# A change to a kernel

A Trainium2 kernel in Tile. Each change is traced through the code before it is run; then its result is given, and at the end why.

## The inputs

From the reference program:

~~~python
D_MODEL = 1024
BATCH = 1
SEQ = 1024
DEPTH = 1
N_MEM = 256
MIX_WIDTH = D_MODEL
POOL_WIDTH = MIX_WIDTH // 2
POOL_GROUPS = 4
POOL_GROUP_DIM = POOL_WIDTH // POOL_GROUPS
POOL_WINDOWS = (2, 4, 8, 16)
GLA_VALUE_WIDTH = MIX_WIDTH - POOL_WIDTH
GLA_KEY_WIDTH = GLA_VALUE_WIDTH // 2
GLA_HEADS = 4
GLA_DK = GLA_KEY_WIDTH // GLA_HEADS
GLA_DV = GLA_VALUE_WIDTH // GLA_HEADS
GLA_GATE_RANK = 16
GLA_GATE_NORMALIZER = 16.0
GLA_CHUNK = 64
OFF_Q = POOL_WIDTH
OFF_K = OFF_Q + GLA_KEY_WIDTH
OFF_V = OFF_K + GLA_KEY_WIDTH
OFF_G = OFF_V + GLA_VALUE_WIDTH
OFF_R = OFF_G + GLA_GATE_RANK
IN_PROJ_WIDTH = OFF_R + GLA_VALUE_WIDTH
XATTN_HEADS = 4
XATTN_HEAD_DIM = D_MODEL // XATTN_HEADS
D_FF = 2816
CONV_WIDTH = 3
EPS = 1e-6
kernel_name = 'hybrid_pool_gla_memxattn_convffn'
_drawn_inputs = setup_inputs
def setup_inputs(seed: int = 0) -> dict:
    key = jax.random.key(seed)
    ks = jax.random.split(key, 24)
    f32 = jnp.float32
    L = DEPTH
    def nrm(k, shape, scale):
        return jax.random.normal(k, shape, f32) * scale
    def gain(k, shape):
        return 1.0 + 0.05 * jax.random.normal(k, shape, f32)
    return {
        'x': jax.random.normal(ks[0], (BATCH, SEQ, D_MODEL), f32),
        'mem': jax.random.normal(ks[1], (BATCH, N_MEM, D_MODEL), f32),
        'norm_mix_w': gain(ks[2], (L, D_MODEL)),
        'w_in': nrm(ks[3], (L, D_MODEL, IN_PROJ_WIDTH), D_MODEL ** -0.5),
        'pool_w': nrm(ks[4], (L, POOL_GROUPS, POOL_GROUP_DIM, POOL_GROUP_DIM), POOL_GROUP_DIM ** -0.5),
        'pool_scale': 0.5 + 0.05 * jax.random.normal(ks[5], (L, POOL_WIDTH), f32),
        'gk_w2': nrm(ks[6], (L, GLA_GATE_RANK, GLA_KEY_WIDTH), GLA_GATE_RANK ** -0.5),
        'gk_b': nrm(ks[7], (L, GLA_KEY_WIDTH), 0.1),
        'gla_norm_w': gain(ks[8], (L, GLA_DV)),
        'w_out': nrm(ks[9], (L, MIX_WIDTH, D_MODEL), MIX_WIDTH ** -0.5),
        'norm_xattn_w': gain(ks[10], (L, D_MODEL)),
        'norm_mem_w': gain(ks[11], (L, D_MODEL)),
        'xattn_wq': nrm(ks[12], (L, D_MODEL, D_MODEL), D_MODEL ** -0.5),
        'xattn_wkv': nrm(ks[13], (L, D_MODEL, 2 * D_MODEL), D_MODEL ** -0.5),
        'xattn_wo': nrm(ks[14], (L, D_MODEL, D_MODEL), D_MODEL ** -0.5),
        'norm_ffn_w': gain(ks[15], (L, D_MODEL)),
        'ffn_w_up': nrm(ks[16], (L, D_MODEL, 2 * D_FF), D_MODEL ** -0.5),
        'ffn_conv_w': nrm(ks[17], (L, CONV_WIDTH, 2 * D_FF), CONV_WIDTH ** -0.5),
        'ffn_conv_b': nrm(ks[18], (L, 2 * D_FF), 0.01),
        'ffn_w_down': nrm(ks[19], (L, D_FF, D_MODEL), D_FF ** -0.5),
        'norm_final_w': gain(ks[20], (D_MODEL,)),
    }
def setup_inputs(seed=0):
    import zlib
    import numpy as np
    out = dict(_drawn_inputs(seed))
    spreads = {}
    factors = {'gk_b': 3.033,
     'norm_xattn_w': 8.0,
     'norm_mem_w': 7.453,
     'ffn_conv_b': 48.639,
     'norm_ffn_w': 8.0}
    for name, (base, spread) in spreads.items():
        noise = np.random.default_rng([zlib.crc32(name.encode()), seed]).standard_normal(out[name].shape)
        drawn = base * np.exp(spread * noise) if base else spread * noise
        out[name] = __import__('jax').numpy.asarray(drawn.astype(out[name].dtype))
    for name, factor in factors.items():
        out[name] = (out[name] * factor).astype(out[name].dtype)
    return out
~~~

## The kernel

This version passes the check below.

~~~python
from contextlib import ExitStack
import concourse.bass as bass
import concourse.tile as tile
from concourse import mybir
from concourse.masks import make_identity
from concourse._compat import with_exitstack
F32 = mybir.dt.float32
F32R = mybir.dt.float32r
AF = mybir.ActivationFunctionType
ALU = mybir.AluOpType
AX = mybir.AxisListType
PSUM = bass.MemoryType.PSUM
P = 128
T = 1024
D = 1024
KT = D // P
TB = 512
NB = T // TB
M = 256
DFF = 2816
NF = DFF // P
EPS = 1e-6
WINDOWS = (2, 4, 8, 16)
HALO = 16
OFF_Q, OFF_K, OFF_V, OFF_R = 512, 768, 1024, 1552
class Pair:
    def __init__(self, hi, lo):
        self.hi, self.lo = hi, lo
    def __getitem__(self, idx):
        return Pair(self.hi[idx], self.lo[idx])
@with_exitstack
def hybrid_layer(ctx: ExitStack, tc: tile.TileContext, x, mem, norm_mix_w, w_in, pool_w, pool_scale,
                 gk_w2, gk_b, gla_norm_w, w_out, norm_xattn_w, norm_mem_w, wq, wkv, wo,
                 norm_ffn_w, w_up, conv_w, conv_b, w_down, norm_final_w, out):
    nc = tc.nc
    const = ctx.enter_context(tc.tile_pool(name="const", bufs=1))
    big = ctx.enter_context(tc.tile_pool(name="big", bufs=40))
    wts = ctx.enter_context(tc.tile_pool(name="wts", bufs=4))
    tmp = ctx.enter_context(tc.tile_pool(name="tmp", bufs=6))
    small = ctx.enter_context(tc.tile_pool(name="small", bufs=8))
    first = ExitStack()
    mixc = first.enter_context(tc.tile_pool(name="mixc", bufs=1))
    psA = first.enter_context(tc.tile_pool(name="psA", bufs=5, space=PSUM))
    psB = first.enter_context(tc.tile_pool(name="psB", bufs=3, space=PSUM))
    uid = [0]
    def nm(s):
        uid[0] += 1
        return f"{s}{uid[0]}"
    def f4(*shape):
        return big.tile([P, *shape], F32, tag="big", name=nm("f"))
    def r4(*shape):
        return big.tile([P, *shape], F32R, tag="big", name=nm("r"))
    def t2(n=528):
        return tmp.tile([P, n], F32, tag="tmp", name=nm("t"))
    def sc(n):
        return small.tile([P, n], F32, tag="small", name=nm("s"))
    def bankA():
        return psA.tile([P, 512], F32, tag="psA", name=nm("pa"))
    def bankB():
        return psB.tile([P, 512], F32, tag="psB", name=nm("pb"))
    def mm3(ps, l, r, start, stop):
        nc.tensor.matmul(ps, l.hi, r.hi, start=start, stop=False)
        nc.tensor.matmul(ps, l.hi, r.lo, start=False, stop=False)
        nc.tensor.matmul(ps, l.lo, r.hi, start=False, stop=stop)
    def split(dst, src, scale=None):
        if scale is None:
            nc.scalar.activation(dst.hi, src, AF.Copy)
            nc.vector.tensor_tensor(dst.lo, src, dst.hi.bitcast(F32), ALU.subtract)
        else:
            nc.scalar.activation(dst.hi, src, AF.Copy, scale=scale)
            nc.vector.scalar_tensor_tensor(dst.lo, src, scale, dst.hi.bitcast(F32), ALU.mult, ALU.subtract)
    def cols(src, c0):
        return chunk((src[:, c0:c0 + P].rearrange("(k p) c -> p k c", p=P), KT, P))
    def rows(src, k0, nk, c0, n):
        return chunk((src[k0 * P:(k0 + nk) * P, c0:c0 + n].rearrange("(k p) c -> p k c", p=P), nk, n))
    def wunit(src, a, b):
        w = Pair(wts.tile([P, a, b], F32R, tag="whi", name=nm("wh")),
                 wts.tile([P, a, b], F32R, tag="wlo", name=nm("wl")))
        ia = nc.scalar.activation(w.hi, src, AF.Copy)
        ib = nc.vector.tensor_tensor(w.lo, src, w.hi.bitcast(F32), ALU.subtract)
        if starting:
            tc.keep_in_program_order(ia)
            tc.keep_in_program_order(ib)
        return w
    def chunk(spec):
        src, a, b = spec
        raw = []
        def unit(half):
            if half == 0:
                raw.append(wts.tile([P, a, b], F32, tag="wraw", bufs=2, name=nm("wr")))
                dma(raw[0], src)
            return wunit(raw[0][:, half * (a // 2):(half + 1) * (a // 2), :], a // 2, b)
        return [lambda: unit(0), lambda: unit(1)]
    class Stream:
        AHEAD = 2
        def __init__(self):
            self.make, self.units, self.pos = [], [], 0
        def load(self, upto):
            while len(self.units) < min(upto, len(self.make)):
                self.units.append(self.make[len(self.units)]())
        def take(self, ahead=AHEAD):
            self.load(self.pos + 1 + ahead)
            w, self.units[self.pos] = self.units[self.pos], None
            self.pos += 1
            return w
    ws = Stream()
    starting = [True]
    class Job:
        def __init__(self, specs, gen):
            self.specs, self.gen, self.done, self.open = specs, gen, False, False
    plan = []
    def job(specs, gen):
        j = Job(specs, gen)
        for c in specs:
            ws.make.extend(c)
        plan.append(j)
        return j
    def step():
        if not plan or not plan[0].open:
            return None
        j = plan[0]
        if not hasattr(j.gen, "__next__"):
            j.gen = j.gen()
        for cost in j.gen:
            return cost
        j.done = True
        plan.pop(0)
        return 0.0
    def fill(us):
        while us > 0:
            c = step()
            if c is None:
                return
            us -= c
    def finish(j):
        while not j.done:
            plan[0].open = True
            step()
    def weave(chain):
        for us in chain:
            fill(us)
    def proj_feat(ps, h, n=TB):
        for k in range(KT):
            if k % 4 == 0:
                w = ws.take()
            mm3(ps, w[:, k % 4, :], h.k(k), k == 0, k == KT - 1)
            yield n * 3 / 2400
    def proj_tok(banks, feat, nk, step_k, n):
        for kc in range(0, nk, step_k // 2):
            w = ws.take()
            for i, ps in enumerate(banks):
                for kk in range(step_k // 2):
                    a = feat.k(kc + kk)
                    mm3(ps, a[:, i * P:(i + 1) * P], w[:, kk, :], kc + kk == 0, kc + kk == nk - 1)
                    yield n * 3 / 2400
    class Feat:
        def __init__(self, n, nk=KT):
            self.per = 1024 // n
            self.hi = [r4(self.per, n) for _ in range(nk // self.per)]
            self.lo = [r4(self.per, n) for _ in range(nk // self.per)]
        def k(self, k):
            return Pair(self.hi[k // self.per][:, k % self.per, :], self.lo[k // self.per][:, k % self.per, :])
        def put(self, k0, nk, c0, n, src, scale=None):
            for j in range(0, nk, self.per):
                m = min(self.per, nk)
                t, o = (k0 + j) // self.per, (k0 + j) % self.per
                split(Pair(self.hi[t][:, o:o + m, c0:c0 + n], self.lo[t][:, o:o + m, c0:c0 + n]),
                      src[:, j:j + m, :], scale)
    class Parts:
        def __init__(self):
            self.parts = []
        def k(self, k):
            return self.parts[k // 2].k(k % 2)
    ident = const.tile([P, P], F32, name="ident")
    make_identity(nc, ident)
    halfneg = const.tile([P, 4], F32, name="halfneg")
    nc.gpsimd.memset(halfneg, -0.5)
    def dma(dst, src):
        ins = nc.sync.dma_start(out=dst, in_=src)
        if starting:
            tc.keep_in_program_order(ins)
    def bcast_row(src, q=nc.gpsimd):
        w = f4(D)
        ins = q.dma_start(out=w, in_=src.partition_broadcast(P))
        if starting:
            tc.keep_in_program_order(ins)
        return w
    def load_x(t):
        xt = f4(D)
        dma(xt, x[t * P:(t + 1) * P, :])
        return xt
    def normed(xt, wb):
        y = f4(D)
        ss = sc(1)
        nc.scalar.activation(y, xt, AF.Square, accum_out=ss)
        nc.gpsimd.tensor_scalar(ss, ss, 1.0 / D, EPS, ALU.mult, ALU.add)
        rs = sc(1)
        nc.gpsimd.tensor_tensor(rs, ss, halfneg[:, 0:1], ALU.pow)
        nc.vector.scalar_tensor_tensor(y, xt, rs, wb, ALU.mult, ALU.mult)
        return y
    def put_T(xn, feat, c0):
        for q in range(2):
            ps = bankB()
            for j in range(4):
                nc.tensor.transpose(ps[:, j * P:(j + 1) * P], xn[:, (4 * q + j) * P:(4 * q + j + 1) * P], ident)
            feat.put(4 * q, 4, c0, P, ps.rearrange("p (k c) -> p k c", k=4))
    def norm_feat(tiles, wb, feat):
        ahead = normed(tiles[0](), wb)
        yield 3.0
        for i in range(len(tiles)):
            xn = ahead
            if i + 1 < len(tiles):
                ahead = normed(tiles[i + 1](), wb)
            put_T(xn, feat, i * P)
            yield 2.5
    hmix = [None, None]
    vv, gl, kf, qf, rr, mixs = ([None, None] for _ in range(6))
    def vg_job(b):
        def gen():
            v = vv[b] = [f4(2, 512), f4(2, 512)]
            g = gl[b] = t2(64).rearrange("p (t c) -> p t c", t=4)
            for half in range(2):
                banks = [bankA() for _ in range(4)]
                yield from proj_tok([ps[:, 0:264] for ps in banks], hmix[b], KT, 4, 264)
                for i, ps in enumerate(banks):
                    vt = v[i // 2][:, i % 2, :]
                    if half == 0:
                        nc.scalar.activation(vt[:, 0:264], ps[:, 0:264], AF.Copy)
                    else:
                        nc.vector.tensor_copy(g[:, i, :], ps[:, 248:264])
                        nc.scalar.activation(vt[:, 264:512], ps[:, 0:248], AF.Copy)
        return job([rows(w_in, kc, 4, OFF_V + half * 264, 264) for half in range(2) for kc in (0, 4)], gen)
    def feat_job(src, c0, nf, h, evac, n=TB):
        def gen():
            for f in range(nf):
                ps = bankA()
                yield from proj_feat(ps[:, 0:n], h(), n)
                evac(f, ps[:, 0:n])
        return job([cols(src, c0 + f * P) for f in range(nf)], gen)
    def kq_job(b, off, dst):
        def evac(f, ps):
            if f == 0:
                dst[b] = f4(2, TB)
            nc.scalar.activation(dst[b][:, f, :], ps, AF.Copy)
        return feat_job(w_in, off, 2, lambda: hmix[b], evac)
    def r_job(b):
        def evac(f, ps):
            if f == 0:
                rr[b] = [f4(2, TB), f4(2, TB)]
            nc.scalar.activation(rr[b][f // 2][:, f % 2, :], ps, AF.Copy)
        return feat_job(w_in, OFF_R, 4, lambda: hmix[b], evac)
    def pool_mm(b, g, pooled):
        ps = bankB()
        nc.tensor.matmul(ps, poolw[:, g, :], pooled[:, 0:TB], start=True, stop=True)
        split(mixs[b].k(g), ps, pscale(g))
    def pool_job(b):
        def gen():
            pend = None
            for g, w in enumerate(WINDOWS):
                ps = bankA()
                yield from proj_feat(ps, hmix[b])
                pt = t2()
                nc.vector.tensor_copy(pt[:, 0:HALO], phalo[:, g, :])
                nc.scalar.activation(pt[:, HALO:], ps, AF.Copy)
                if b + 1 < NB:
                    nc.vector.tensor_copy(phalo[:, g, :], pt[:, TB:])
                s, o = pt, 0
                for j in range(g + 1):
                    d = 1 << j
                    o += d
                    s2 = t2()
                    nc.vector.tensor_tensor(s2[:, o:], s[:, o:], s[:, o - d:TB + HALO - d], ALU.add)
                    s = s2
                pooled = s2 = t2()
                nc.vector.scalar_tensor_tensor(pooled[:, 0:TB], s[:, HALO:], 1.0 / w, pt[:, HALO:], ALU.mult,
                                               ALU.subtract)
                if b == 0:
                    nc.vector.tensor_tensor(pooled[:, 0:w], s[:, HALO:HALO + w], invcnt[:, 0:w], ALU.mult)
                    nc.vector.tensor_tensor(pooled[:, 0:w], pooled[:, 0:w], pt[:, HALO:HALO + w], ALU.subtract)
                if pend:
                    pool_mm(*pend)
                    yield 0.9
                pend = (b, g, pooled)
            yield from spare(5.0)
            pool_mm(*pend)
        return job([cols(w_in, g * P) for g in range(4)], gen)
    def spare(us):
        return
        yield
    xres = [None] * 8
    def tok_job(src, feat, b, c0, n, reload=False):
        sk = 1024 // n
        def gen():
            banks = [bankA() for _ in range(4)]
            yield from proj_tok([ps[:, 0:n] for ps in banks], feat(), KT, sk, n)
            if reload:
                for i in range(4):
                    xres[4 * b + i] = load_x(4 * b + i)
            for i in range(4):
                xr = xres[4 * b + i][:, c0:c0 + n]
                nc.vector.tensor_tensor(xr, banks[i][:, 0:n], xr, ALU.add)
        return job([rows(src, kc, sk, c0, n) for kc in range(0, KT, sk)], gen)
    mem_t = Pair(None, None)
    att = {}
    def kmem_evac(f, ps):
        if f == 0:
            att["K"] = Feat(M)
        att["K"].put(f, 1, 0, M, ps.unsqueeze(1))
    def vmem_gen():
        V = att["V"] = [Pair(r4(D), r4(D)) for _ in range(2)]
        for half in range(2):
            banks = [bankA() for _ in range(2)]
            yield from proj_tok(banks, att["m"], KT, 2, 512)
            for i in range(2):
                split(V[i][:, half * 512:(half + 1) * 512], banks[i])
    hx, oo = [None, None], [None, None]
    def q_job(b, hd):
        def evac(f, ps):
            if f == 0:
                att["q", b, hd] = Feat(TB, 2)
            att["q", b, hd].put(f, 1, 0, TB, ps.unsqueeze(1), 0.0625)
        return feat_job(wq, hd * 256, 2, lambda: hx[b], evac)
    J = {}
    J["km"] = feat_job(wkv, 0, 8, lambda: att["m"], kmem_evac, M)
    J["vm"] = job([rows(wkv, kc, 2, D + half * 512, 512) for half in range(2) for kc in range(0, KT, 2)], vmem_gen)
    for b in range(NB):
        J["vg", b] = vg_job(b)
        J["k", b] = kq_job(b, OFF_K, kf)
        J["q", b] = kq_job(b, OFF_Q, qf)
        J["r", b] = r_job(b)
        J["p", b] = pool_job(b)
        for c0 in (0, 512):
            J["wout", b, c0] = tok_job(w_out, lambda b=b: mixs[b], b, c0, 512, c0 == 0)
    for hd in range(4):
        J["xq", 0, hd] = q_job(0, hd)
    for hd in range(4):
        J["xq", 1, hd] = q_job(1, hd)
        J["wo", 0, hd] = tok_job(wo, lambda: oo[0], 0, hd * 256, 256)
    for c0 in (0, 512):
        J["wo", 1, c0] = tok_job(wo, lambda: oo[1], 1, c0, 512)
    def allow(*keys):
        for k in keys:
            J[k].open = True
    def load_m(i):
        mt = f4(D)
        dma(mt, mem[i * P:(i + 1) * P, :])
        return mt
    mts = [load_m(0)]
    wb_mem = bcast_row(norm_mem_w, nc.sync)
    mts.append(load_m(1))
    att["m"] = Feat(M)
    xn = [normed(mts[i], wb_mem) for i in range(2)]
    ws.load(2)
    put_T(xn[0], att["m"], 0)
    put_T(xn[1], att["m"], P)
    xts = [load_x(i) for i in range(2)]
    wb_mix = bcast_row(norm_mix_w, nc.sync)
    xts += [load_x(i) for i in range(2, 4)]
    hmix[0] = Feat(TB)
    rows_a = f4(P)
    rows_b = f4(P)
    nc.gpsimd.dma_start(out=rows_a[0:88, :], in_=conv_w[0:2, :].rearrange("w (f p) -> (w f) p", p=P))
    nc.gpsimd.dma_start(out=rows_b[0:44, :], in_=conv_w[2, :].rearrange("(f p) -> f p", p=P))
    nc.gpsimd.dma_start(out=rows_b[44:88, :], in_=conv_b.rearrange("(f p) -> f p", p=P))
    nc.gpsimd.dma_start(out=rows_b[88:92, :], in_=pool_scale.rearrange("(f p) -> f p", p=P))
    nc.gpsimd.dma_start(out=rows_b[92:93, :], in_=gla_norm_w.rearrange("(f p) -> f p", p=P))
    gkw = mixc.tile([17, 256], F32, name="gkw")
    nc.gpsimd.dma_start(out=gkw[0:16, :], in_=gk_w2)
    nc.gpsimd.dma_start(out=gkw[16:17, :], in_=gk_b.rearrange("(o c) -> o c", o=1))
    poolw = mixc.tile([P, 4, P], F32, name="poolw")
    nc.gpsimd.dma_start(out=poolw, in_=pool_w.rearrange("g c d -> c g d"))
    tm = mixc.tile([P, 130], F32, name="tm")
    nc.gpsimd.memset(tm, 0.0)
    nc.gpsimd.memset(tm[0:64, 0:64], -0.0625)
    nc.gpsimd.memset(tm[64:128, 64:128], 0.0625)
    nc.gpsimd.memset(tm[0:64, 128:129], 0.0625)
    nc.gpsimd.memset(tm[64:128, 129:130], 0.0625)
    nc.gpsimd.affine_select(out=tm[0:64, 0:64], in_=tm[0:64, 0:64], pattern=[[-1, 64]], compare_op=ALU.is_gt,
                            fill=0.0, base=0, channel_multiplier=1)
    nc.gpsimd.affine_select(out=tm[64:128, 64:128], in_=tm[64:128, 64:128], pattern=[[1, 64]],
                            compare_op=ALU.is_ge, fill=0.0, base=0, channel_multiplier=-1)
    invcnt = mixc.tile([P, 16], F32, name="invcnt")
    for t in range(16):
        nc.gpsimd.memset(invcnt[:, t:t + 1], 1.0 / (t + 1))
    glT = mixc.tile([17, TB], F32, name="glT")
    nc.gpsimd.memset(glT, 1.0)
    qbd = mixc.tile([P, 2, 2, P], F32, name="qbd")
    nc.gpsimd.memset(qbd, 0.0)
    state = mixc.tile([P, 2, P], F32, name="state")
    phalo = mixc.tile([P, 4, HALO], F32, name="phalo")
    nc.gpsimd.memset(phalo, 0.0)
    vec = const.tile([P, 181], F32, name="vec")
    def make_vec():
        ps = bankB()
        nc.tensor.transpose(ps[:, 0:88], rows_a[0:88, :], ident[0:88, 0:88])
        nc.tensor.transpose(ps[:, 88:181], rows_b[0:93, :], ident[0:93, 0:93])
        nc.vector.tensor_copy(vec, ps[:, 0:181])
    def cw(j, f):
        return vec[:, j * 44 + f:j * 44 + f + 1]
    def cb(f):
        return vec[:, 132 + f:133 + f]
    def pscale(g):
        return vec[:, 176 + g:177 + g]
    gnw = vec[:, 180:181]
    def gla(b):
        lg = f4(4, 256)
        ps = bankB()
        for i in range(4):
            nc.tensor.transpose(ps[0:16, i * P:(i + 1) * P], gl[b][:, i, :], ident)
        nc.vector.tensor_copy(glT[0:16, :], ps[0:16, :])
        yield 1.0
        zs = []
        for j in range(2):
            ps = bankB()
            for i in range(2):
                c = 2 * j + i
                nc.tensor.matmul(ps[:, i * 256:(i + 1) * 256], glT[:, c * P:(c + 1) * P], gkw, start=True, stop=True)
            a = t2(512)
            nc.scalar.activation(a, ps, AF.Abs)
            zs.append((ps, a))
        for ps, a in zs:
            nc.scalar.activation(a, a, AF.Exp, scale=-1.0)
        for ps, a in zs:
            nc.scalar.activation(a, a, AF.Ln, bias=1.0)
        for j, (ps, a) in enumerate(zs):
            nc.vector.scalar_tensor_tensor(lg[:, 2 * j:2 * j + 2, :].rearrange("p t c -> p (t c)"), ps, 0.0, a,
                                           ALU.min, ALU.subtract)
        yield 5.0
        v, k, q = vv[b], kf[b], qf[b]
        pend = None
        for c in range(4):
            first = b == 0 and c == 0
            cs = slice(c * P, (c + 1) * P)
            vc = v[c // 2][:, c % 2, :]
            ps = bankB()
            gm = ps[:, 0:260].rearrange("p (h i) -> p h i", h=2)
            for hp in range(2):
                nc.tensor.matmul(gm[:, hp, :], lg[:, c, hp * P:(hp + 1) * P], tm, start=True, stop=True)
            e1 = t2(260).rearrange("p (h i) -> p h i", h=2)
            nc.scalar.activation(e1, gm, AF.Exp)
            kk = t2(512)
            ks = kk[:, 0:256].rearrange("p (h i) -> p h i", h=2)
            kt = kk[:, 256:512]
            nc.scalar.activation(ks, gm[:, :, 0:P], AF.Exp, scale=-1.0)
            qs = qbd
            for hh in range(2):
                ps_ = slice(64 * hh, 64 * hh + 64)
                nc.vector.scalar_tensor_tensor(qs[ps_, :, hh, :], q[ps_, :, cs], 0.125, e1[ps_, :, 0:P],
                                               ALU.mult, ALU.mult)
            nc.vector.tensor_tensor(ks, ks, k[:, :, cs], ALU.mult)
            if not first:
                for hp in range(2):
                    nc.vector.tensor_scalar(state[:, hp, :], state[:, hp, :], e1[:, hp, P:P + 1], None, ALU.mult)
            if pend:
                pend()
            yield 3.0
            ps = bankB()
            for hp in range(2):
                nc.tensor.matmul(ps[:, hp * 256:(hp + 1) * 256], ks[:, hp, :],
                                 qs[:, hp, :, :].rearrange("p h i -> p (h i)"), start=True, stop=True)
            st = t2(512)
            nc.scalar.activation(st, ps, AF.Copy)
            st3 = st.rearrange("p (h i) -> p h i", h=4)
            nc.gpsimd.affine_select(out=st3, in_=st3, pattern=[[0, 4], [1, P]], compare_op=ALU.is_ge, fill=0.0,
                                    base=0, channel_multiplier=-1)
            ps = bankB()
            for hp in range(2):
                nc.tensor.transpose(ps[:, hp * P:(hp + 1) * P], ks[:, hp, :], ident)
            nc.scalar.activation(kt, ps[:, 0:256], AF.Copy)
            yield 2.5
            po = bankB()
            for h in range(4):
                hp, hh = h // 2, h % 2
                o = po[:, h * P:(h + 1) * P]
                nc.tensor.matmul(o, st3[:, h, :], vc[:, h * P:(h + 1) * P], start=True, stop=first)
                if not first:
                    nc.tensor.matmul(o, qs[:, hp, hh, :], state[:, hp, :], start=False, stop=True)
            if not (b == NB - 1 and c == 3):
                ps = bankB()
                kv = ps.rearrange("p (h e) -> p h e", h=2)
                for hp in range(2):
                    nc.tensor.matmul(kv[:, hp, :], kt[:, hp * P:(hp + 1) * P], vc[:, hp * 256:(hp + 1) * 256],
                                     start=True, stop=True)
                for hh in range(2):
                    ps_ = slice(64 * hh, 64 * hh + 64)
                    kvd = kv[ps_, :, hh * P:(hh + 1) * P]
                    if first:
                        nc.vector.tensor_copy(state[ps_, :, :], kvd)
                    else:
                        nc.vector.tensor_tensor(state[ps_, :, :], kvd, state[ps_, :, :], ALU.add)
                for hp in range(2):
                    nc.vector.tensor_scalar(state[:, hp, :], state[:, hp, :], e1[:, hp, P + 1:P + 2], None, ALU.mult)
            on = t2(512)
            on3 = on.rearrange("p (h e) -> p h e", h=4)
            po3 = po.rearrange("p (h e) -> p h e", h=4)
            nc.scalar.activation(on, po, AF.Square)
            ss = sc(4)
            nc.vector.tensor_reduce(ss, on3, AX.X, ALU.add)
            nc.gpsimd.tensor_scalar(ss, ss, 1.0 / P, EPS, ALU.mult, ALU.add)
            rs = sc(4)
            nc.gpsimd.tensor_tensor(rs, ss, halfneg, ALU.pow)
            nc.vector.tensor_tensor(on3, po3, rs.unsqueeze(2).broadcast_to([P, 4, P]), ALU.mult)
            def close(on3=on3, c=c, cs=cs):
                finish(J["r", b])
                if c == 0:
                    for t in rr[b]:
                        nc.scalar.activation(t, t, AF.Silu)
                ps = bankB()
                for h in range(4):
                    nc.tensor.transpose(ps[:, h * P:(h + 1) * P], on3[:, h, :], ident)
                ps3 = ps.rearrange("p (h e) -> p h e", h=4)
                m = t2(512).rearrange("p (h e) -> p h e", h=4)
                for j in range(2):
                    nc.vector.scalar_tensor_tensor(m[:, 2 * j:2 * j + 2, :], ps3[:, 2 * j:2 * j + 2, :], gnw,
                                                   rr[b][j][:, :, cs], ALU.mult, ALU.mult)
                mixs[b].put(4, 4, c * P, P, m)
            pend = close
            yield 2.0
        yield 2.0
        pend()
    starting.clear()
    allow("km", "vm")
    weave(norm_feat([lambda i=i: xts[i] for i in range(4)], wb_mix, hmix[0]))
    make_vec()
    finish(J["vm"])
    mixs[0] = Feat(TB)
    finish(J["q", 0])
    allow(("r", 0), ("p", 0))
    weave(gla(0))
    finish(J["p", 0])
    allow(("wout", 0, 0), ("wout", 0, 512))
    hmix[1] = Feat(TB)
    weave(norm_feat([lambda i=i: load_x(4 + i) for i in range(4)], wb_mix, hmix[1]))
    finish(J["q", 1])
    mixs[1] = Feat(TB)
    allow(("r", 1), ("p", 1))
    wb_x = bcast_row(norm_xattn_w)
    weave(gla(1))
    finish(J["p", 1])
    allow(("wout", 1, 0), ("wout", 1, 512))
    hx[0] = Feat(TB)
    weave(norm_feat([lambda i=i: xres[i] for i in range(4)], wb_x, hx[0]))
    def attend(b, hd):
        q, K, V = att["q", b, hd], att["K"], att["V"]
        if hd == 0:
            oo[b] = Parts()
        pT = Feat(TB, 2)
        prs = []
        for i in range(2):
            ps = bankB()
            for t in range(2):
                ts_ = slice((2 * i + t) * P, (2 * i + t + 1) * P)
                for kk in range(2):
                    mm3(ps[:, t * M:(t + 1) * M], q.k(kk)[:, ts_], K.k(2 * hd + kk), kk == 0, kk == 1)
            ps3 = ps.rearrange("p (t m) -> p t m", t=2)
            mx = sc(2)
            nc.vector.tensor_reduce(mx, ps3, AX.X, ALU.max, negate=True)
            pr = t2(512)
            sm = sc(2)
            for t in range(2):
                nc.scalar.activation(pr[:, t * M:(t + 1) * M], ps3[:, t, :], AF.Exp,
                                     bias=mx[:, t:t + 1], accum_out=sm[:, t:t + 1])
            rc = sc(2)
            nc.vector.reciprocal(rc, sm)
            for t in range(2):
                nc.vector.tensor_scalar(pr[:, t * M:(t + 1) * M], pr[:, t * M:(t + 1) * M],
                                        rc[:, t:t + 1], None, ALU.mult)
            prs.append(pr)
            yield 1.0 + i
        for i in range(2):
            ps = bankB()
            for mc in range(2):
                for t in range(2):
                    nc.tensor.transpose(ps[:, (2 * mc + t) * P:(2 * mc + t + 1) * P],
                                        prs[i][:, t * M + mc * P:t * M + (mc + 1) * P], ident)
            pT.put(0, 2, 2 * i * P, 2 * P, ps.rearrange("p (j t) -> p j t", j=2))
            yield 1.0 + i
        o = Feat(TB, 2)
        oo[b].parts.append(o)
        for e in range(2):
            f = 2 * hd + e
            ps = bankA()
            for mc in range(2):
                mm3(ps, V[mc][:, f * P:(f + 1) * P], pT.k(mc), mc == 0, mc == 1)
            o.put(e, 1, 0, TB, ps.unsqueeze(1))
    finish(J["wout", 1, 512])
    allow(("xq", 0, 0))
    hx[1] = Feat(TB)
    weave(norm_feat([lambda i=i: xres[4 + i] for i in range(4)], wb_x, hx[1]))
    finish(J["xq", 0, 0])
    for hd in range(4):
        nxt = ("xq", 0, hd + 1) if hd < 3 else ("xq", 1, 0)
        allow(nxt)
        weave(attend(0, hd))
        finish(J[nxt])
    for hd in range(4):
        finish(J["xq", 1, hd])
        allow(("wo", 0, hd))
        weave(attend(1, hd))
    finish(J["wo", 0, 3])
    allow(("wo", 1, 0), ("wo", 1, 512))
    wb_f = bcast_row(norm_ffn_w)
    H3 = [Feat(TB)]
    weave(norm_feat([lambda i=i: xres[i] for i in range(4)], wb_f, H3[0]))
    finish(J["wo", 1, 512])
    first.close()
    psU = ctx.enter_context(tc.tile_pool(name="psU", bufs=6, space=PSUM))
    psB = ctx.enter_context(tc.tile_pool(name="psD", bufs=2, space=PSUM))
    wsum = ctx.enter_context(tc.tile_pool(name="wsum", bufs=2))
    def bankU():
        return psU.tile([P, 512], F32, tag="psU", name=nm("pu"))
    def s2():
        return wsum.tile([P, 512], F32, tag="wsum", name=nm("ws"))
    def asf(r):
        return r.bitcast(F32)
    FP = 2
    NPLAIN = 2
    HK = KT // 2
    gs = {}
    raws = [0]
    def conv(ps, f, halo, keep):
        if keep:
            h = sc(2)
            nc.vector.tensor_copy(h, ps[:, TB - 2:TB])
        c = t2(512)
        nc.scalar.activation(c, ps, AF.Identity, bias=cb(f), scale=cw(2, f))
        nc.vector.scalar_tensor_tensor(c[:, 1:], ps[:, 0:TB - 1], cw(1, f), c[:, 1:], ALU.mult, ALU.add)
        nc.vector.scalar_tensor_tensor(c[:, 2:], ps[:, 0:TB - 2], cw(0, f), c[:, 2:], ALU.mult, ALU.add)
        if halo is not None:
            nc.vector.scalar_tensor_tensor(c[:, 0:1], halo[:, 1:2], cw(1, f), c[:, 0:1], ALU.mult, ALU.add)
            nc.vector.scalar_tensor_tensor(c[:, 0:2], halo, cw(0, f), c[:, 0:2], ALU.mult, ALU.add)
        return (c, h) if keep else (c, None)
    def swiglu(f, b, cg, cv):
        nc.scalar.activation(cg, cg, AF.Silu)
        nc.vector.tensor_tensor(cg, cg, cv, ALU.mult)
        g = r4(2, TB)
        gs[f, b] = Pair(g[:, 0, :], g[:, 1, :])
        split(gs[f, b], cg)
    def up_plain(f):
        def gen():
            u, halo, c = {}, {}, {}
            order = [(i, b) for i in range(2) for b in range(NB)]
            if f == 0:
                order = [(i, b) for b in range(NB) for i in range(2)]
            for i, b in order:
                if b == 0:
                    u[i] = [ws.take(0), ws.take(0 if f == 0 else ws.AHEAD)]
                ps = bankU()
                for k in range(KT):
                    mm3(ps, u[i][k // HK][:, k % HK, :], H3[b].k(k), k == 0, k == KT - 1)
                    yield 0.65
                c[i, b], halo[i] = conv(ps, i * NF + f, halo.get(i), b == 0)
                if (1 - i, b) in c:
                    swiglu(f, b, c[0, b], c[1, b])
        return job([cols(w_up, (off + f) * P) for off in (0, NF)], gen)
    def strassen_units(f):
        st = {}
        def raw(i):
            raws[0] += 1
            pool, tag, bufs = (wsum, "wraw3", 1) if raws[0] % 3 == 0 else (wts, "wraw", 2)
            t = pool.tile([P, KT, P], F32, tag=tag, bufs=bufs, name=nm("wr"))
            c0 = (i * NF + f) * P
            dma(t, w_up[:, c0:c0 + P].rearrange("(k p) c -> p k c", p=P))
            return t[:, 0:HK, :], t[:, HK:KT, :]
        def v4():
            return s2().rearrange("p (k c) -> p k c", k=HK)
        def a11():
            st[11], st[12] = raw(0)
            return wunit(st[11], HK, P)
        def n2():
            st[21], st[22] = raw(1)
            st[1], st[2] = v4(), v4()
            nc.gpsimd.tensor_tensor(st[1], st[21], st[22], ALU.add)
            nc.gpsimd.tensor_tensor(st[2], st[1], st[11], ALU.subtract)
            return wunit(st[2], HK, P)
        def n3():
            st[3] = v4()
            nc.gpsimd.tensor_tensor(st[3], st[11], st[21], ALU.subtract)
            return wunit(st[3], HK, P)
        def n4():
            nc.gpsimd.tensor_tensor(st[2], st[12], st[2], ALU.subtract)
            return wunit(st[2], HK, P)
        return [a11, n2, lambda: wunit(st[12], HK, P), lambda: wunit(st[1], HK, P), n3, n4,
                lambda: wunit(st[22], HK, P)]
    def up_strassen(f):
        fg, fv = f, NF + f
        def gen():
            def product(B):
                w, ps = ws.take(), bankU()
                for k in range(HK):
                    mm3(ps, w[:, k, :], B(k), k == 0, k == HK - 1)
                    yield 0.65
                return ps
            def add(dst, ps, other):
                nc.vector.tensor_tensor(dst, ps, other, ALU.add)
            ps = yield from product(lambda k: H3[0].k(k))
            g0, u, w, v1 = t2(512), t2(512), None, None
            nc.scalar.activation(g0, ps, AF.Copy)
            ps = yield from product(lambda k: TT[2].k(k))
            add(u, ps, g0)
            ps = yield from product(lambda k: H3[0].k(HK + k))
            add(g0, ps, g0)
            cg0, hg = conv(g0, fg, None, True)
            ps = yield from product(lambda k: TT[1].k(k))
            g1 = t2(512)
            add(g1, ps, u)
            ps = yield from product(lambda k: H3[1].k(k))
            v1 = t2(512)
            add(v1, ps, g1)
            add(u, ps, u)
            ps = yield from product(lambda k: H3[1].k(HK + k))
            add(g1, ps, g1)
            cg1, _ = conv(g1, fg, hg, False)
            ps = yield from product(lambda k: TT[4].k(k))
            add(u, ps, u)
            cv0, hv = conv(u, fv, None, True)
            swiglu(f, 0, cg0, cv0)
            cv1, _ = conv(v1, fv, hv, False)
            swiglu(f, 1, cg1, cv1)
        return job([strassen_units(f)], gen)
    def down_mm(ps, part, t, u):
        for i in range(FP):
            g = gs[part * FP + i, t // 4]
            mm3(ps, g[:, (t % 4) * P:(t % 4 + 1) * P], u[i][:, 0, :], i == 0, i == FP - 1)
            yield 0.65
    def down_job(part):
        last = part == NF // FP - 1
        def gen():
            if last:
                wb = bcast_row(norm_final_w)
                u = [ws.take(0) for _ in range(4)]
                for t in range(8):
                    for half in range(2):
                        ps = bankB() if (2 * t + half) % 3 else bankU()
                        yield from down_mm(ps, part, t, u[2 * half:])
                        xr = xres[t][:, half * 512:(half + 1) * 512]
                        nc.vector.tensor_tensor(xr, ps, xr, ALU.add)
                    nc.sync.dma_start(out=out[t * P:(t + 1) * P, :], in_=normed(xres[t], wb))
                return
            for half in range(2):
                u = [ws.take(0), ws.take()]
                for t in range(8):
                    ps = bankB()
                    yield from down_mm(ps, part, t, u)
                    xr = xres[t][:, half * 512:(half + 1) * 512]
                    nc.vector.tensor_tensor(xr, ps, xr, ALU.add)
        return job([rows(w_down, part * FP, FP, half * 512, 512) for half in range(2)], gen)
    def up_job(f):
        return up_plain(f) if f < NPLAIN else up_strassen(f)
    ups, downs = [up_job(0), up_job(1)], []
    for part in range(NF // FP):
        if 2 * part + 2 < NF:
            ups.append(up_job(2 * part + 2))
        downs.append(down_job(part))
        if 2 * part + 3 < NF:
            ups.append(up_job(2 * part + 3))
    TT = {i: None for i in (1, 2, 4)}
    def whole(feat, k):
        h = feat.k(k)
        r = t2(512)
        nc.gpsimd.tensor_tensor(r, asf(h.hi), asf(h.lo), ALU.add)
        return r
    def put1(feat, k, src):
        feat.put(k, 1, 0, TB, src.unsqueeze(1))
    def sums():
        for i in TT:
            TT[i] = Feat(TB, HK)
        for k in range(HK):
            b11, b12 = whole(H3[0], k), whole(H3[1], k)
            nc.vector.tensor_tensor(b11, b12, b11, ALU.subtract)
            put1(TT[1], k, b11)
            b22 = whole(H3[1], HK + k)
            nc.vector.tensor_tensor(b22, b22, b11, ALU.subtract)
            put1(TT[2], k, b22)
            b21 = whole(H3[0], HK + k)
            nc.vector.tensor_tensor(b21, b21, b22, ALU.subtract)
            put1(TT[4], k, b21)
            yield 5.0
    def sums3():
        for k in range(HK):
            b12, b22 = whole(H3[1], k), whole(H3[1], HK + k)
            nc.vector.tensor_tensor(b22, b22, b12, ALU.subtract)
            put1(H3[1], k, b22)
    ws.load(ws.pos + 2)
    H3.append(Feat(TB))
    ups[0].open = True
    n3 = norm_feat([lambda i=i: xres[4 + i] for i in range(4)], wb_f, H3[1])
    for us in n3:
        fill(min(us, 2.0))
    ups[1].open = True
    weave(sums())
    finish(ups[1])
    sums3()
    for j in list(plan):
        finish(j)
_INS = ["x", "mem", "norm_mix_w", "w_in", "pool_w", "pool_scale", "gk_w2", "gk_b", "gla_norm_w", "w_out",
        "norm_xattn_w", "norm_mem_w", "xattn_wq", "xattn_wkv", "xattn_wo", "norm_ffn_w", "ffn_w_up",
        "ffn_conv_w", "ffn_conv_b", "ffn_w_down", "norm_final_w"]
def kernel(**inputs):
    import numpy as _np
    import concourse.bacc as _bacc
    from concourse.bass_utils import run_bass_kernel_spmd as _run
    nc = _bacc.Bacc("TRN2", target_bir_lowering=False, num_devices=1)
    arrays, args = {}, []
    for name in _INS:
        a = _np.ascontiguousarray(inputs[name])
        if name != "norm_final_w":
            a = a.reshape(a.shape[1:])
        arrays[f"in_{name}_dram"] = a
        args.append(nc.dram_tensor(f"in_{name}_dram", a.shape, mybir.dt.from_np(a.dtype), kind="ExternalInput").ap())
    args.append(nc.dram_tensor("out_0_dram", (T, D), F32, kind="ExternalOutput").ap())
    with tile.TileContext(nc) as tc:
        hybrid_layer(tc, *args)
    r = _run(nc, [arrays], core_ids=[0])
    return r.results[0]["out_0_dram"].reshape(1, T, D)
~~~

## The check

Each version is built for the chip and then run in the instruction-level simulator with its race detector on. The run must end, and the outputs must be finite and agree with the reference within bounds. A version can fail by a data race, a semaphore race, a deadlock, NaN or inf, wrong values, a read of memory that it has not written, or a refusal by the build. The simulator fills memory that was never written with NaN and refuses most reads of bytes that still belong to an earlier tile. Tile gives a tile its slot at its first write; tiles of one tag take their slots in the order in which the code first writes them, while other ready work may be reordered; a deadlock over slots is found when the kernel is built.

## Change 1, to the kernel above

~~~diff
--- before.py
+++ after.py
@@ -43,6 +43,7 @@
     psA = first.enter_context(tc.tile_pool(name="psA", bufs=5, space=PSUM))
     psB = first.enter_context(tc.tile_pool(name="psB", bufs=3, space=PSUM))
     uid = [0]
+    psum_open = [True]
     def nm(s):
         uid[0] += 1
         return f"{s}{uid[0]}"
@@ -57,6 +58,8 @@
     def bankA():
         return psA.tile([P, 512], F32, tag="psA", name=nm("pa"))
     def bankB():
+        if not psum_open:
+            return bankU()
         return psB.tile([P, 512], F32, tag="psB", name=nm("pb"))
     def mm3(ps, l, r, start, stop):
         nc.tensor.matmul(ps, l.hi, r.hi, start=start, stop=False)
@@ -604,11 +607,10 @@
     weave(norm_feat([lambda i=i: xres[i] for i in range(4)], wb_f, H3[0]))
     finish(J["wo", 1, 512])
     first.close()
-    psU = ctx.enter_context(tc.tile_pool(name="psU", bufs=6, space=PSUM))
-    psB = ctx.enter_context(tc.tile_pool(name="psD", bufs=2, space=PSUM))
+    psU = ctx.enter_context(tc.tile_pool(name="psU", bufs=8, space=PSUM))
+    psum_open.clear()
+    bankU = lambda: psU.tile([P, 512], F32, tag="psU", name=nm("pu"))
     wsum = ctx.enter_context(tc.tile_pool(name="wsum", bufs=2))
-    def bankU():
-        return psU.tile([P, 512], F32, tag="psU", name=nm("pu"))
     def s2():
         return wsum.tile([P, 512], F32, tag="wsum", name=nm("ws"))
     def asf(r):
@@ -682,7 +684,7 @@
             return wunit(st[2], HK, P)
         return [a11, n2, lambda: wunit(st[12], HK, P), lambda: wunit(st[1], HK, P), n3, n4,
                 lambda: wunit(st[22], HK, P)]
-    def up_strassen(f):
+    def up_strassen(f, between=None):
         fg, fv = f, NF + f
         def gen():
             def product(B):
@@ -701,6 +703,8 @@
             ps = yield from product(lambda k: H3[0].k(HK + k))
             add(g0, ps, g0)
             cg0, hg = conv(g0, fg, None, True)
+            if between:
+                yield from between[1]()
             ps = yield from product(lambda k: TT[1].k(k))
             g1 = t2(512)
             add(g1, ps, u)
@@ -717,13 +721,16 @@
             swiglu(f, 0, cg0, cv0)
             cv1, _ = conv(v1, fv, hv, False)
             swiglu(f, 1, cg1, cv1)
-        return job([strassen_units(f)], gen)
+        units = strassen_units(f)
+        if between:
+            return job([units[:3], *between[0], units[3:]], gen)
+        return job([units], gen)
     def down_mm(ps, part, t, u):
         for i in range(FP):
             g = gs[part * FP + i, t // 4]
             mm3(ps, g[:, (t % 4) * P:(t % 4 + 1) * P], u[i][:, 0, :], i == 0, i == FP - 1)
             yield 0.65
-    def down_job(part):
+    def down(part):
         last = part == NF // FP - 1
         def gen():
             if last:
@@ -731,7 +738,7 @@
                 u = [ws.take(0) for _ in range(4)]
                 for t in range(8):
                     for half in range(2):
-                        ps = bankB() if (2 * t + half) % 3 else bankU()
+                        ps = bankU()
                         yield from down_mm(ps, part, t, u[2 * half:])
                         xr = xres[t][:, half * 512:(half + 1) * 512]
                         nc.vector.tensor_tensor(xr, ps, xr, ALU.add)
@@ -740,20 +747,20 @@
             for half in range(2):
                 u = [ws.take(0), ws.take()]
                 for t in range(8):
-                    ps = bankB()
+                    ps = bankU()
                     yield from down_mm(ps, part, t, u)
                     xr = xres[t][:, half * 512:(half + 1) * 512]
                     nc.vector.tensor_tensor(xr, ps, xr, ALU.add)
-        return job([rows(w_down, part * FP, FP, half * 512, 512) for half in range(2)], gen)
-    def up_job(f):
-        return up_plain(f) if f < NPLAIN else up_strassen(f)
-    ups, downs = [up_job(0), up_job(1)], []
-    for part in range(NF // FP):
+        return [rows(w_down, part * FP, FP, half * 512, 512) for half in range(2)], gen
+    plain = [up_plain(f) for f in range(NPLAIN)]
+    up_strassen(2, down(0))
+    up_strassen(3)
+    for part in range(1, NF // FP):
         if 2 * part + 2 < NF:
-            ups.append(up_job(2 * part + 2))
-        downs.append(down_job(part))
+            up_strassen(2 * part + 2)
+        job(*down(part))
         if 2 * part + 3 < NF:
-            ups.append(up_job(2 * part + 3))
+            up_strassen(2 * part + 3)
     TT = {i: None for i in (1, 2, 4)}
     def whole(feat, k):
         h = feat.k(k)
@@ -783,13 +790,13 @@
             put1(H3[1], k, b22)
     ws.load(ws.pos + 2)
     H3.append(Feat(TB))
-    ups[0].open = True
+    plain[0].open = True
     n3 = norm_feat([lambda i=i: xres[4 + i] for i in range(4)], wb_f, H3[1])
     for us in n3:
         fill(min(us, 2.0))
-    ups[1].open = True
+    plain[1].open = True
     weave(sums())
-    finish(ups[1])
+    finish(plain[1])
     sums3()
     for j in list(plan):
         finish(j)
~~~

### Trace

1. The hunks in order.
- `psum_open = [True]`: a new Python flag.
- `bankB` returns `bankU()` once the flag is empty.
- After `first.close()`: `psU` goes from 6 to 8 bufs, pool `psD` goes, the flag is cleared, `bankU` becomes a lambda.
- `up_strassen(f, between=None)`: a new argument.
- `yield from between[1]()` after the third product and `conv(g0, ...)`; touches tags `whi`, `wlo`, `wraw`, `wraw3`, `wsum`, `tmp`, `psU`, `xres`, `gs`.
- The unit list becomes `units[:3], *between[0], units[3:]`.
- `down_job` becomes `down`, returns specs and generator, and uses `bankU()` only.
- The plan: `up_strassen(2, down(0))`, `up_strassen(3)`, then parts 1..10.
- `ups[0..1]` renamed `plain[0..1]`.

2. PSUM and names. `first.close()` frees psA (5) and psB (3). psU takes 8 tiles of `[P, 512]` fp32, 2 KiB each, and the Trainium skill (PSUM — Partial Sum Buffer) gives 8 banks of 2 KiB per partition: it fits exactly. `bankU` is assigned in the enclosing function before `put_T` for `H3[1]` calls `bankB`. Every psU tile is written by matmuls or transposes and read directly after. Names and banks are sound.

3. Plan coverage. Jobs: plain 0, 1; up 2 with down 0 inside; up 3; part 1: up 4, down 1, up 5; part 9: up 20, down 9, up 21; part 10: `22 < 22` false, down 10 only. Down 0 reads `gs[0, b]` and `gs[1, b]`, written by the plain jobs, finished by `finish(plain[1])`. Down 1 reads `gs[2..3]` after ups 2 and 3. Every `gs` key exists when read.

4. Stream order in job f = 2. `job` runs `ws.make.extend(c)` per spec. Indices from the job's start: 0 a11, 1 n2, 2 st12, 3..6 down units d0..d3, 7 st1, 8 n3, 9 n4, 10 st22. The generator takes three products, then `[ws.take(0), ws.take()]` twice (3, 4 and 5, 6), then four products (7..10) against `TT[1]`, `H3[1].k(k)`, `H3[1].k(HK + k)`, `TT[4]`. Makers and takers match one to one.

5. `whi`/`wlo` slots, bufs = 4. At the take of index 4, `load` reaches index 6: d0..d3 are live and st12's matmuls are already traced. At the take of index 6, load reaches 8: st1 and n3 need the slots of d0 and d1, whose readers are half 0's matmuls, traced earlier. This matches the pattern of any down job but the last; four slots suffice here.

6. Raw tiles. `pool, tag, bufs = (wsum, "wraw3", 1) if raws[0] % 3 == 0 else (wts, "wraw", 2)`. `raws` starts at 0 and only `raw` raises it. For f = 2: a11 makes `raws` 1, tile A in `wraw`; n2 makes it 2, tile B in `wraw`. Both `wraw` slots are now held. `chunk` puts every down raw in the same tag: `wts.tile([P, a, b], F32, tag="wraw", bufs=2, ...)`. Call the two down raws D0 (index 3) and D1 (index 5).

7. Readers of A (`st[11]`, `st[12]`): a11's `wunit`; n2's `st[1], st[11]` subtract; the st12 `wunit`; n3's `tensor_tensor(st[3], st[11], st[21], ...)` at index 8; n4's `tensor_tensor(st[2], st[12], st[2], ...)` at index 9. Readers of B (`st[21]`, `st[22]`): n2; n3 at index 8; `wunit(st[22], HK, P)` at index 10. A is released after n4's GpSimd instruction, B after the index-10 split.

8. The question: can D0 get a `wraw` slot? First-write order in the tag is A, B, D0, D1. With two slots, D0's DMA needs A or B released. In the passing order the down units followed index 6 of a complete Strassen job, so both raws were finished before. Now D0 comes at index 3, ahead of the last readers of both.

9. Can B go early? B's last readers write the index-10 tiles of `whi` and `wlo`. Tiles of one tag are first written in code order, so index 10's `whi` comes after index 3's `whi`. That write is `nc.scalar.activation(w.hi, src, AF.Copy)` with `src = raw[0][...]`, that is D0. So B's release lies behind D0's DMA.

10. Can A go early? The scheduler may reorder ready work, so n3 and n4's GpSimd instructions are tested alone. n4's subtract rewrites `st[2]` in place; it needs only n2's `wunit` reads of `st[2]` done, which is possible early. n3's subtract is the first write of `st[3] = v4()`, a tile of tag `wsum` in a pool with bufs = 2. The tag's order is `st[1]`, `st[2]`, `st[3]`, so `st[3]` needs one of those two released.
- `st[1]` is last read by `wunit(st[1], HK, P)` at index 7, whose `whi` write comes after index 3's.
- `st[2]` is last read by n4's `wunit(st[2], HK, P)` at index 9, likewise after index 3's.
Both releases lie behind D0. So n3 cannot run, and A stays held.

11. The cycle in full. D0's DMA needs a `wraw` slot. A's slot needs n3; n3 needs a `wsum` slot; a `wsum` slot needs the `whi` write of index 7 or 9; those follow the `whi` write of index 3; that write reads D0. B's slot needs n3 as well, and index 10. No other tile sits in `wraw`, and `wraw3` is not used before `raws` = 3, the a11 of f = 3. No reordering opens either path.

12. Cross-check with the passing code at the job seam. After f = 2 (A, B in `wraw`), f = 3's a11 goes to `wraw3`, which is free, and down raws were created only after all seven units. The `% 3` rotation covers the Strassen raws only; `chunk` has no such escape, which is why the insertion breaks it.

13. Remaining places. `tmp` (6 bufs): during down 0, `u`, `g0` and `cg0` exist, and down 0 allocates no `t2`. `hg` from `sc(2)` stays live with no new small tile. The `xres` adds keep their operands, one PSUM input on VectorE. In `big`, `gs[0..1]` are now released earlier than before. Job f = 3 then f = 4 run with no down between, using `raws` 3, 4, 5, 6; that seam is never reached.

14. Weighing. The PSUM merge, the renames and the stream order hold. The slot cycle of step 11 over `wraw`, `wsum` and `whi` follows from the allocation order and is certain on every schedule. A deadlock over slots is found when the kernel is built, so it comes before any simulation, and no value, race or stale read is reached. The forecast is a deadlock, with D0's DMA unable to obtain a `wraw` slot while A and B are held.

Verdict before the run: it deadlocks (chance of passing: 4 in 100).

### Result

The version deadlocked.

~~~text
DeadlockException: Deadlock detected!
Tile wr1332_6899 (needed by I-6900, InstDMACopy from kernel.py::182) is waiting for a slot of tag 'wraw3' of pool 'wsum' (bufs=1); all of that tag's slots are held by wr1289_6697.
Tile wr1246_6465 (needed by I-6466, InstDMACopy from kernel.py::182) is waiting for a slot of tag 'wraw' of pool 'wts' (bufs=2); all of that tag's slots are held by wr1218_6329, wr1221_6335.
Tile ws1270_6587 (needed by I-6588, InstTensorTensor from kernel.py::680) is waiting for a slot of tag 'wsum' of pool 'wsum' (bufs=2); all of that tag's slots are held by ws1222_6337, ws1223_6338.
If the tiles on a line above must be live at the same time, raise bufs= for their tag or give some of them another tag.
  line 819, in kernel: with tile.TileContext(nc) as tc:
~~~

## Trying a fix

Step 11 found it. The `wraw` line is D0: wr1246 waits on A and B, wr1218 and wr1221. The `wsum` line is n3: ws1270 waits on `st[1]` and `st[2]`, ws1222 and ws1223. The `wraw3` wait, wr1332 on wr1289, is downstream. Down 0's raws need another slot.

~~~diff
--- before.py
+++ after.py
@@ -75,6 +75,6 @@
     def cols(src, c0):
         return chunk((src[:, c0:c0 + P].rearrange("(k p) c -> p k c", p=P), KT, P))
-    def rows(src, k0, nk, c0, n):
-        return chunk((src[k0 * P:(k0 + nk) * P, c0:c0 + n].rearrange("(k p) c -> p k c", p=P), nk, n))
+    def rows(src, k0, nk, c0, n, third=False):
+        return chunk((src[k0 * P:(k0 + nk) * P, c0:c0 + n].rearrange("(k p) c -> p k c", p=P), nk, n), third)
     def wunit(src, a, b):
         w = Pair(wts.tile([P, a, b], F32R, tag="whi", name=nm("wh")),
@@ -86,10 +86,11 @@
             tc.keep_in_program_order(ib)
         return w
-    def chunk(spec):
+    def chunk(spec, third=False):
         src, a, b = spec
         raw = []
         def unit(half):
             if half == 0:
-                raw.append(wts.tile([P, a, b], F32, tag="wraw", bufs=2, name=nm("wr")))
+                pool, tag, bufs = (wsum, "wraw3", 1) if third else (wts, "wraw", 2)
+                raw.append(pool.tile([P, a, b], F32, tag=tag, bufs=bufs, name=nm("wr")))
                 dma(raw[0], src)
             return wunit(raw[0][:, half * (a // 2):(half + 1) * (a // 2), :], a // 2, b)
@@ -752,5 +753,5 @@
                     xr = xres[t][:, half * 512:(half + 1) * 512]
                     nc.vector.tensor_tensor(xr, ps, xr, ALU.add)
-        return [rows(w_down, part * FP, FP, half * 512, 512) for half in range(2)], gen
+        return [rows(w_down, part * FP, FP, half * 512, 512, part == 0) for half in range(2)], gen
     plain = [up_plain(f) for f in range(NPLAIN)]
     up_strassen(2, down(0))
~~~

D0 and D1 take the single `wraw3` slot in turn while A and B stay in `wraw`. D1 follows D0's two splits, and the a11 of f = 3 follows D1's. Index 7 can then write `whi` and free `st[1]` for n3. Both tiles are 4 KiB, so no space is added. The remaining risk is a further wait over `tmp` or `big` that the deadlock hid; down 0 writes no tile of either, so it is small. Chance of passing: 91 in 100.

The patched version passed the check.

The run confirms that the build finds a slot order and that the outputs agree, for the check only, as the patched version was not run on a chip. The sentence before the run that down 0 writes no tile of `tmp` or `big` is false for `big`: its adds write the `xres` tiles, which come from `f4`. It takes no new tile of either tag, and that is what the estimate needed. The patch cures the fault and keeps the insertion. It gives up an overlap: D1's load waits for D0's two splits, and the a11 load of f = 3 for D1's. The argument `part == 0` covers down 0 alone, so another `between` job would need its own check.

## Why change 1 failed

The deciding rule is the builder's, and the check's description states it: a slot is given at first write, in code order within a tag, and other ready work may be reordered only within that limit. Reordering therefore cannot move a reader of a held tile ahead of a tile that must be written before that reader's own output gets its slot, here in `whi` for index 10 and in `wsum` for n3.

In the passing kernel the down raws came after all seven units of a job. No down tile then stood between the Strassen raws of a job and their last readers.

On a chip. The build stops while the instructions are being ordered, so no program exists and nothing reaches a chip.

The trace in hindsight. Steps 6 to 11 decided it. Step 6 put both Strassen raws in `wraw`, and step 10 closed the escape through `st[3]` and `wsum`. The message shows both waits with the holders that the trace predicted.

Step 1 lists too much for the inserted generator. Its takes load no further than index 8 and down 0 takes no `t2`, so it touches neither `wraw3` nor `tmp`, as steps 11 and 13 have it.

Step 13 needs a qualification where it says "that seam is never reached". The a11 raw of f = 3 already held `wraw3` at the deadlock, and the n2 raw of f = 4 was queued for it. That wait followed from the same cycle, since the a11 raw cannot be released before the stalled units ahead of it.

The patched version keeps the 8-buffer `psU`, the stream order and f = 3 followed by f = 4, which bears out steps 2, 4 and 5 for the check.

To carry over. When a change inserts one job's allocations into the middle of another's, list for each shared tag which tiles are still live at the insertion point and compare that count with bufs, running any rotation counter such as `raws[0] % 3` by hand. Follow each holder's last reader through the other tags to see whether its release lies behind the new tile.
